# First two modulation pairs moved from VectorE dot products to TensorE matmuls, with new weight layout, staging buffers and a reordered opening section

A Trainium2 kernel in Tile, reviewed for correctness before it was run.

## The reference

~~~python
import math
import jax, jax.numpy as jnp
from jax import lax
import numpy as np
D_MODEL = 1024
BATCH = 1
SEQ = 2048
DEPTH = 1
D_MIX = D_MODEL
RET_WIDTH = D_MIX // 2
RET_HEADS = 8
RET_HEAD_DIM = RET_WIDTH // RET_HEADS
CONV_WIDTH = D_MIX - RET_WIDTH
CONV_GROUPS = 8
CONV_GROUP_DIM = CONV_WIDTH // CONV_GROUPS
SHORT_CONV_K = 3
CHUNK = 128
D_FF = 2816
FFN_CONV_K = 3
ROPE_BASE = 10000.0
EPS = 1e-6
N_MOD = 6
IN_COLS = 4 * RET_WIDTH + 3 * CONV_WIDTH
kernel_name = "hymba_retention_shortconv_convglu_adaln"
def rms_norm(x, g):
    xf = x.astype(jnp.float32)
    y = xf * lax.rsqrt(jnp.mean(xf * xf, axis=-1, keepdims=True) + EPS)
    return (y * g.astype(jnp.float32)).astype(x.dtype)
def group_rms_norm(x, g, n_groups):
    b, s, w = x.shape
    xf = x.astype(jnp.float32).reshape(b, s, n_groups, w // n_groups)
    xf = xf * lax.rsqrt(jnp.mean(xf * xf, axis=-1, keepdims=True) + EPS)
    return (xf.reshape(b, s, w) * g.astype(jnp.float32)).astype(x.dtype)
def modulate(h, shift, scale):
    return h * (1.0 + scale[:, None, :]) + shift[:, None, :]
def causal_dwconv(x, w):
    k = w.shape[0]
    s = x.shape[1]
    xp = jnp.pad(x, ((0, 0), (k - 1, 0), (0, 0)))
    y = xp[:, 0:s, :] * w[0]
    for j in range(1, k):
        y = y + xp[:, j:j + s, :] * w[j]
    return y
def rotary(x, positions):
    half = x.shape[-1] // 2
    inv_freq = ROPE_BASE ** (-jnp.arange(half, dtype=jnp.float32) / half)
    ang = positions.astype(jnp.float32)[..., None] * inv_freq
    cos = jnp.cos(ang)[:, :, None, :]
    sin = jnp.sin(ang)[:, :, None, :]
    xf = x.astype(jnp.float32)
    x1, x2 = xf[..., :half], xf[..., half:]
    return jnp.concatenate([x1 * cos - x2 * sin, x1 * sin + x2 * cos], axis=-1)
def retention_chunkwise(q, k, v):
    b, s, h, dh = q.shape
    nc = s // CHUNK
    log_gamma = jnp.log1p(-jnp.exp2(-5.0 - jnp.arange(h, dtype=jnp.float32)))
    q = q.reshape(b, nc, CHUNK, h, dh)
    k = k.reshape(b, nc, CHUNK, h, dh) * (dh ** -0.5)
    v = v.reshape(b, nc, CHUNK, h, dh)
    idx = jnp.arange(CHUNK, dtype=jnp.float32)
    rel = idx[:, None] - idx[None, :]
    decay_mask = jnp.where(rel[None] >= 0.0,
                           jnp.exp(jnp.maximum(rel, 0.0)[None] * log_gamma[:, None, None]),
                           0.0)
    scores = jnp.einsum('bnqhd,bnkhd->bnhqk', q, k) * decay_mask[None, None]
    y_inner = jnp.einsum('bnhqk,bnkhd->bnqhd', scores, v)
    zeta = jnp.exp((CHUNK - 1.0 - idx)[None, :] * log_gamma[:, None])
    kv_chunk = jnp.einsum('bnkhd,hk,bnkhe->bnhde', k, zeta, v)
    chunk_decay = jnp.exp(CHUNK * log_gamma)[None, :, None, None]
    def step(state, kv):
        return state * chunk_decay + kv, state
    init = jnp.zeros((b, h, dh, dh), dtype=jnp.float32)
    _, r_prev = lax.scan(step, init, jnp.moveaxis(kv_chunk, 1, 0))
    r_prev = jnp.moveaxis(r_prev, 0, 1)
    xi = jnp.exp((idx + 1.0)[None, :] * log_gamma[:, None])
    y_cross = jnp.einsum('bnqhd,bnhde,hq->bnqhe', q, r_prev, xi)
    return (y_inner + y_cross).reshape(b, s, h, dh)
def setup_inputs(seed: int = 0) -> dict:
    key = jax.random.key(seed)
    ks = jax.random.split(key, 20)
    f32 = jnp.float32
    d = D_MODEL
    def nrm(k, shape, scale):
        return jax.random.normal(k, shape, dtype=f32) * scale
    x = nrm(ks[0], (BATCH, SEQ, d), 1.0)
    c = nrm(ks[1], (BATCH, d), 1.0)
    positions = jnp.broadcast_to(jnp.arange(SEQ, dtype=jnp.int32)[None, :], (BATCH, SEQ))
    return {
        "x": x,
        "c": c,
        "positions": positions,
        "mod_w": nrm(ks[2], (DEPTH, d, N_MOD * d), 0.5 * d ** -0.5),
        "mod_b": nrm(ks[3], (DEPTH, N_MOD * d), 0.01),
        "norm1_g": 1.0 + nrm(ks[4], (DEPTH, d), 0.02),
        "w_in": nrm(ks[5], (DEPTH, d, IN_COLS), d ** -0.5),
        "ret_norm_g": 1.0 + nrm(ks[6], (DEPTH, RET_WIDTH), 0.02),
        "short_conv_w": nrm(ks[7], (DEPTH, SHORT_CONV_K, CONV_WIDTH), SHORT_CONV_K ** -0.5),
        "conv_norm_g": 1.0 + nrm(ks[8], (DEPTH, CONV_WIDTH), 0.02),
        "w_out": nrm(ks[9], (DEPTH, D_MIX, d), D_MIX ** -0.5),
        "norm2_g": 1.0 + nrm(ks[10], (DEPTH, d), 0.02),
        "w_up": nrm(ks[11], (DEPTH, d, 2 * D_FF), d ** -0.5),
        "ffn_conv_w": nrm(ks[12], (DEPTH, FFN_CONV_K, D_FF), FFN_CONV_K ** -0.5),
        "ffn_conv_b": nrm(ks[13], (DEPTH, D_FF), 0.01),
        "w_down": nrm(ks[14], (DEPTH, D_FF, d), D_FF ** -0.5),
        "final_mod_w": nrm(ks[15], (d, 2 * d), 0.5 * d ** -0.5),
        "final_mod_b": nrm(ks[16], (2 * d,), 0.01),
        "final_norm_g": 1.0 + nrm(ks[17], (d,), 0.02),
    }
def reference(x, c, positions, mod_w, mod_b, norm1_g, w_in, ret_norm_g, short_conv_w,
              conv_norm_g, w_out, norm2_g, w_up, ffn_conv_w, ffn_conv_b, w_down,
              final_mod_w, final_mod_b, final_norm_g):
    b, s, d = x.shape
    c_act = jax.nn.silu(c)
    for layer in range(DEPTH):
        mod = (c_act @ mod_w[layer] + mod_b[layer]).reshape(b, N_MOD, d)
        shift1, scale1, gate1 = mod[:, 0], mod[:, 1], mod[:, 2]
        shift2, scale2, gate2 = mod[:, 3], mod[:, 4], mod[:, 5]
        h = modulate(rms_norm(x, norm1_g[layer]), shift1, scale1)
        proj = h @ w_in[layer]
        q, k, v, g, cb, cc, cx = jnp.split(
            proj,
            [RET_WIDTH, 2 * RET_WIDTH, 3 * RET_WIDTH, 4 * RET_WIDTH,
             4 * RET_WIDTH + CONV_WIDTH, 4 * RET_WIDTH + 2 * CONV_WIDTH],
            axis=-1)
        q = rotary(q.reshape(b, s, RET_HEADS, RET_HEAD_DIM), positions)
        k = rotary(k.reshape(b, s, RET_HEADS, RET_HEAD_DIM), positions)
        v = v.reshape(b, s, RET_HEADS, RET_HEAD_DIM).astype(jnp.float32)
        y_ret = retention_chunkwise(q, k, v).reshape(b, s, RET_WIDTH).astype(x.dtype)
        y_ret = group_rms_norm(y_ret, ret_norm_g[layer], RET_HEADS) * jax.nn.silu(g)
        y_conv = cb * causal_dwconv(cc * cx, short_conv_w[layer])
        y_conv = group_rms_norm(y_conv, conv_norm_g[layer], CONV_GROUPS)
        mixed = jnp.concatenate([y_ret, y_conv], axis=-1) @ w_out[layer]
        x = x + gate1[:, None, :] * mixed
        h = modulate(rms_norm(x, norm2_g[layer]), shift2, scale2)
        up = h @ w_up[layer]
        a, val = up[..., :D_FF], up[..., D_FF:]
        a = causal_dwconv(a, ffn_conv_w[layer]) + ffn_conv_b[layer]
        ffn = (jax.nn.silu(a) * val) @ w_down[layer]
        x = x + gate2[:, None, :] * ffn
    fmod = (c_act @ final_mod_w + final_mod_b).reshape(b, 2, d)
    return modulate(rms_norm(x, final_norm_g), fmod[:, 0], fmod[:, 1])
_drawn_inputs = setup_inputs
def setup_inputs(seed=0):
    import zlib
    import numpy as np
    out = dict(_drawn_inputs(seed))
    spreads = {}
    factors = {'mod_b': 4.467,
     'norm1_g': 6.42,
     'ret_norm_g': 8.0,
     'conv_norm_g': 8.0,
     'norm2_g': 8.0,
     'ffn_conv_b': 8.0,
     'final_mod_b': 4.513,
     'final_norm_g': 3.021}
    for name, (base, spread) in spreads.items():
        noise = np.random.default_rng([zlib.crc32(name.encode()), seed]).standard_normal(out[name].shape)
        drawn = base * np.exp(spread * noise) if base else spread * noise
        out[name] = __import__('jax').numpy.asarray(drawn.astype(out[name].dtype))
    for name, factor in factors.items():
        out[name] = (out[name] * factor).astype(out[name].dtype)
    return out
~~~

## The kernel before

This version passed the check below.

Parts that the change does not touch are left out, as marked.

~~~python
from contextlib import ExitStack
import concourse.bass as bass
import concourse.tile as tile
from concourse import mybir
from concourse.masks import make_identity
from concourse._compat import with_exitstack
F32 = mybir.dt.float32
F32R = mybir.dt.float32r
I32 = mybir.dt.int32
AF = mybir.ActivationFunctionType
ALU = mybir.AluOpType
AX = mybir.AxisListType
D = 1024
SEQ = 2048
DFF = 2816
KC = D // 128
FC = DFF // 128
NB = 4
TB = 512
NPAIR = 4
EPS = 1e-6
SMALL = (("norm1_g", 8), ("norm2_g", 8), ("final_norm_g", 8), ("mod_b", 64), ("conv_norm_g", 4),
         ("ret_norm_g", 4), ("short_conv_w", 12), ("ffn_conv_w", 66), ("ffn_conv_b", 22), ("xi", 8),
         ("xi2", 8), ("ksc", 8), ("invf", 32), ("cdec", 4))
PI = 3.141592653589793
@with_exitstack
def hybrid_layer(ctx, tc, a):
    nc = tc.nc
    V, S, T, G = nc.vector, nc.scalar, nc.tensor, nc.gpsimd
    cst = ctx.enter_context(tc.tile_pool(name="cst", bufs=1))
    base, wts = ExitStack(), ExitStack()
    actp = base.enter_context(tc.tile_pool(name="actp", bufs=16))
    fo = base.enter_context(tc.tile_pool(name="fo", bufs=4))
    sp = wts.enter_context(tc.tile_pool(name="sp", bufs=7, side="right"))
    whlp = wts.enter_context(tc.tile_pool(name="whlp", bufs=4, side="right"))
    rawp = wts.enter_context(tc.tile_pool(name="rawp", bufs=3, side="right"))
    dram = ctx.enter_context(tc.tile_pool(name="dram", bufs=1, space=bass.MemoryType.DRAM))
    psp = ctx.enter_context(tc.tile_pool(name="psp", bufs=1, space=bass.MemoryType.PSUM))
    uid = [0]
    def nm(s):
        uid[0] += 1
        return f"{s}{uid[0]}"
    def ps_mm():
        return psp.tile([128, 512], F32, tag="mm", bufs=4, name=nm("mm"))
    def ps_tag(t):
        return psp.tile([128, 512], F32, tag=t, bufs=4 if t == "mm" else 1, name=nm(t))
    def ft_o():
        return fo.tile([128, 512], F32, tag="fo", name=nm("fo"))
    inner = [None]
    def ft():
        return inner[0].tile([128, 512], F32, tag="fi", name=nm("fi"))
    def new_ss():
        return fo.tile([128, 512], F32, tag="ss", bufs=2, name=nm("ss"))
    def small(n=8):
        return sp.tile([128, n], F32, tag="s", name=nm("s"))
# ... lines 56 to 64 left out
    def split_w(src):
        raw = rawp.tile([128, 1024], F32, tag="raw", name=nm("raw"))
        nc.sync.dma_start(raw, src)
        w = whlp.tile([128, 2, 1024], F32R, tag="w", name=nm("w"))
        S.copy(w[:, 0, :], raw)
        V.tensor_tensor(w[:, 1, :], raw, w[:, 0, :].bitcast(F32), op=ALU.subtract)
        return w
    OUT_ORDER = (2, 0, 1, 3)
# ... lines 73 to 88 left out
    def load_const(ap, shape, tag, dt=F32, pool=None, q=None):
        t = (pool or cst).tile(shape, dt, tag=tag, name=tag)
        (q or nc.gpsimd).dma_start(t, ap)
        return t
    cp = cst.tile([128, sum(n for _, n in SMALL)], F32, tag="cp", name="cp")
    nc.scalar.dma_start(cp, a["small"])
    off, sm = 0, {}
    for n, w in SMALL:
        sm[n] = cp[:, off : off + w]
        off += w
    n1g, n2g, fng, mb = (sm[n] for n in ("norm1_g", "norm2_g", "final_norm_g", "mod_b"))
    cng, rng, fcb, xi, xi2, ksc, invf, cdec = (sm[n] for n in ("conv_norm_g", "ret_norm_g", "ffn_conv_b", "xi",
                                                               "xi2", "ksc", "invf", "cdec"))
    scw = sm["short_conv_w"].rearrange("p (j t) -> p j t", t=3)
    fcw = sm["ffn_conv_w"].rearrange("p (j t) -> p j t", t=3)
    ones = cst.tile([128, 128], F32, tag="ones", name="ones")
    V.memset(ones, 1.0)
    ident = cst.tile([128, 128], F32, tag="ident", name="ident")
    make_identity(nc, ident)
    mod = cst.tile([128, 64], F32, tag="mod", name="mod")
    amul = cst.tile([128, 3, KC], F32, tag="amul", name="amul")
    pad = cst.tile([128, 64], F32, tag="pad", name="pad")
    G.memset(pad, 0.0)
    zero = cst.tile([128, 1], F32, tag="zero", name="zero")
    V.memset(zero, 0.0)
    eps = cst.tile([128, 1], F32, tag="eps", name="eps")
    V.memset(eps, EPS)
    SH = (0, 24, 48)
    def shift_of(s, k):
        return mod[:, SH[s] + 2 * k : SH[s] + 2 * k + 1]
    def gate_of(s, m):
        return mod[:, (16, 40)[s] + m : (16, 40)[s] + m + 1]
    def mod_pair(u, load):
        part = small(4)
        for q in range(4):
            raw = load(a["mod_w"][u, q])
            half = cact[:, 512 * (q % 2) : 512 * (q % 2 + 1)]
            V.scalar_tensor_tensor(raw, raw, 1.0, half, op0=ALU.mult, op1=ALU.mult, accum_out=part[:, q : q + 1])
        p3 = part.rearrange("p (a b) -> p a b", b=2)
        V.tensor_tensor(mod[:, 2 * u : 2 * u + 2], p3[:, :, 0], p3[:, :, 1], op=ALU.add)
        V.tensor_tensor(mod[:, 2 * u : 2 * u + 2], mod[:, 2 * u : 2 * u + 2], mb[:, 2 * u : 2 * u + 2], op=ALU.add)
        for s, g in enumerate((n1g, n2g, fng)):
            j = u - SH[s] // 2
            if 0 <= j < KC:
                V.scalar_tensor_tensor(amul[:, s, j : j + 1], mod[:, 2 * u + 1 : 2 * u + 2], 1.0, g[:, j : j + 1],
                                       op0=ALU.add, op1=ALU.mult)
    def part_sum(sel, x, tag, n=512):
        q = fo.tile([128, 2, 512], F32R, tag="q", bufs=1, name=nm("q"))[:, :, 0:n]
        split_act(q, x)
        ps = ps_tag(tag)[:, 0:n]
        for i in range(2):
            T.matmul(ps, sel, q[:, i, :], start=i == 0, stop=i == 1)
        return ps
    def col_rsqrt(ss, out, tag, tmp):
        ps = part_sum(onesr, ss, tag)
        v, t = tmp(), tmp()
        S.activation(v, ps, AF.Identity, bias=eps, scale=1.0 / D)
        rsqrt(v, out, t, True)
    def col_sum(ps, x, n, first, last):
        for c in range(n):
            T.matmul(ps[:, c : c + 1], x[:, 128 * c : 128 * (c + 1)], ones[:, 0:1], start=first,
                     stop=last and (first or c == n - 1))
    def row_rsqrt(ps, n, tag):
        v, r, t = small(n), small(n), small(n)
        V.tensor_scalar(v, ps[:, 0:n], 1.0 / D, EPS, op0=ALU.mult, op1=ALU.add)
        rsqrt(v, r, t)
        out = ps_tag(tag)
        for c in range(n):
            T.matmul(out[:, 128 * c : 128 * (c + 1)], r[:, c : c + 1].broadcast_to([128, 128]), ident,
# ... lines 158 to 169 left out
    def new_act():
        return actp.tile([128, 2, 512], F32R, tag="act", name=nm("act"))
    def shift_split(t, s, k):
        S.activation(t, t, AF.Identity, bias=shift_of(s, k), scale=amul[:, s, k : k + 1])
        h = new_act()
        split_act(h, t)
        return h
    def modulated(x, r, s, k, tmp):
        t = tmp()
        V.tensor_tensor(t, x, r, op=ALU.mult)
        return shift_split(t, s, k)
    def mm3(out, lhs, rhs, first, last, on=False):
        T.matmul(out, lhs[0], rhs[0], start=first, stop=False, skip_group_check=on)
        T.matmul(out, lhs[0], rhs[1], start=False, stop=False, skip_group_check=on)
        T.matmul(out, lhs[1], rhs[0], start=False, stop=last, skip_group_check=on)
    x1d = [[dram.tile([128, 512], F32, tag=f"x1_{b}_{m}", name=f"x1_{b}_{m}") for m in range(KC)]
           for b in range(NB)]
    r2d = [dram.tile([128, 512], F32, tag=f"r2_{b}", name=f"r2_{b}") for b in range(NB)]
    def xT(b, k):
        return a["x"][128 * k : 128 * (k + 1), TB * b : TB * (b + 1)]
    p1 = ExitStack()
    xp = p1.enter_context(tc.tile_pool(name="xp", bufs=4))
    kvg = p1.enter_context(tc.tile_pool(name="kvg", bufs=4))
    rp = p1.enter_context(tc.tile_pool(name="rp", bufs=1))
    c1 = p1.enter_context(tc.tile_pool(name="c1", bufs=1))
    pf = ExitStack()
    inner[0] = pf.enter_context(tc.tile_pool(name="fi", bufs=5, side="right"))
    cact = c1.tile([128, D], F32, tag="cact", name="cact")
    posi = load_const(a["positions"], [128, 16], "posi", I32, c1)
    warm_act = small(1)
    S.activation(warm_act, ones[:, 0:1], AF.Silu)
    xs0 = [kvg.tile([128, 512], F32, tag="kq"[k % 2], name=nm("x0")) for k in range(KC)]
    for k in range(KC):
        nc.sync.dma_start(xs0[k], xT(0, k))
    nc.sync.dma_start(cact, a["c"])
    posf = c1.tile([128, 16], F32, tag="posf", name="posf")
    def rope_tables(b):
        cs = slice(4 * b, 4 * b + 4)
        tmp = rp.tile([128, 2, 128], F32, tag="rope", name=nm("rope"))
        sinT, cosT = (rp.tile([128, 4, 32], F32, tag=t, bufs=2, name=nm(t)) for t in ("sin", "cos"))
        ang, kt = tmp[:, 0, :], tmp[:, 1, :]
        V.tensor_tensor(ang.rearrange("p (c i) -> p c i", i=32),
                        posf[:, cs].unsqueeze(2).broadcast_to([128, 4, 32]),
                        invf.unsqueeze(1).broadcast_to([128, 4, 32]), op=ALU.mult)
        magic = 12582912.0
        parts = two_pi_parts()
        for sc in (2.0 ** 20, 2.0 ** 10, 1.0):
            V.tensor_scalar(kt, ang, 1.0 / (sc * 2.0 * PI), magic, op0=ALU.mult, op1=ALU.add)
            V.tensor_scalar(kt, kt, magic, None, op0=ALU.subtract)
            for p in parts:
                V.scalar_tensor_tensor(ang, kt, -p * sc, ang, op0=ALU.mult, op1=ALU.add)
        lim = 3.1415925
        V.tensor_scalar(ang, ang, lim, -lim, op0=ALU.min, op1=ALU.max)
# ... lines 223 to 234 left out
    def rotary(ps, c, tag):
        sinT, cosT = rope
        dst = kvg.tile([128, 512], F32, tag=tag, name=nm(tag))
        cb = cosT[:, c : c + 1, :].unsqueeze(1).broadcast_to([128, 8, 2, 32])
        sb = sinT[:, c : c + 1, :].broadcast_to([128, 8, 32])
        m1, m2 = ft(), ft()
        p4, a4, b4, d4 = h4(ps), h4(m1), h4(m2), h4(dst)
        V.tensor_tensor(a4, p4, cb, op=ALU.mult)
# ... lines 243 to 247 left out
    def scaled_v(ps):
        vt = kvg.tile([128, 512], F32, tag="v", name=nm("v"))
        V.tensor_tensor(h3(vt), h3(ps), ksc.unsqueeze(2).broadcast_to([128, 8, 64]), op=ALU.mult)
        return vt
    def gate(ps):
        t = kvg.tile([128, 512], F32, tag="g", name=nm("g"))
        S.activation(t, ps, AF.Silu)
        return t
    def tok(h, k, t):
        return [h[k][:, i, 128 * t : 128 * (t + 1)] for i in range(2)]
    def proj_step(h, which, wt, ps):
        w = get_w("w_tok", which, wt)
        for t in range(4):
            for kk in range(2):
                k = 2 * wt + kk
                mm3(ps[t], tok(h, k, t), [w[:, i, 512 * kk : 512 * (kk + 1)] for i in range(2)],
                    k == 0, k == KC - 1)
    def proj_tok(h, which, between=None):
        ps = [ps_mm() for _ in range(4)]
# ... lines 267 to 271 left out
    def feat_mm(h, w):
        ps = ps_mm()
        for k in range(KC):
            mm3(ps, [w[:, i, 128 * k : 128 * (k + 1)] for i in range(2)],
                [h[k][:, i, :] for i in range(2)], k == 0, k == KC - 1)
        return ps
    state = [None]
    class Retention:
        def __init__(self, gc, kt, vt, qt, gt, mixed):
            self.gc, self.k, self.v, self.q, self.g, self.mixed = gc, kt, vt, qt, gt, mixed
        def turn(self):
            self.T = []
            for i, src in enumerate((self.k, self.q)):
                ps = ps_tag(f"sc{i}")
                for p in range(NPAIR):
                    s = slice(128 * p, 128 * (p + 1))
                    T.transpose(ps[:, s], src[:, s], ident)
                t = rp.tile([128, 4, 128], F32, tag="KQ"[i] + "T", name=nm("KQT"))
                S.copy(flat(t), ps)
                self.T.append(t)
        def scores(self):
            KT, QT = self.T
            self.P = []
            pss = [ps_tag(f"sc{e}") for e in range(2)]
            for p in range(NPAIR):
                for e in range(2):
                    T.matmul(pss[e][:, 128 * p : 128 * (p + 1)], KT[64 * e : 64 * e + 64, p, :],
                             QT[64 * e : 64 * e + 64, p, :], start=True, stop=True)
            for e, ps in enumerate(pss):
                pt = rp.tile([128, 4, 128], F32, tag=f"P{e}", name=nm("P"))
# ... lines 302 to 304 left out
        def values(self):
            y, old, QT, P = ps_tag("y"), state[0], self.T[1], self.P
            for p in range(NPAIR):
                if old is not None:
# ... lines 309 to 313 left out
            if self.gc < SEQ // 128 - 1:
                kv = ps_tag("misc")
                for p in range(NPAIR):
                    s = slice(128 * p, 128 * (p + 1))
# ... lines 318 to 320 left out
                for e in range(2):
                    d = slice(64 * e, 64 * e + 64)
                    dec = cdec[d, :].unsqueeze(2).broadcast_to([64, 4, 64])
                    if old is None:
                        V.tensor_tensor(new[d, :, d], kv3[d, :, d], dec, op=ALU.mult)
# ... lines 326 to 328 left out
                state[0] = new
            sq = ft()
            S.activation(sq, y, AF.Square)
            v, r, t = small(), small(), small()
            V.reduce_sum(v, h3(sq), axis=AX.X)
            V.tensor_tensor(v, v, xi2, op=ALU.mult)
            V.tensor_scalar(v, v, EPS, None, op0=ALU.add)
            rsqrt(v, r, t)
# ... lines 337 to 340 left out
        def back(self):
            ty = ps_tag("misc")
            for p in range(4):
                s = slice(128 * p, 128 * (p + 1))
                T.transpose(ty[:, s], self.y1[:, s], ident)
            c = self.gc % 4
            cs = slice(128 * c, 128 * (c + 1))
            for p in range(4):
                s = slice(128 * p, 128 * (p + 1))
                m = self.mixed[p]
                S.activation(m[:, 0, cs], ty[:, s], AF.Identity, bias=zero, scale=rng[:, p : p + 1])
                V.scalar_tensor_tensor(m[:, 1, cs], ty[:, s], rng[:, p : p + 1], m[:, 0, cs].bitcast(F32),
                                       op0=ALU.mult, op1=ALU.subtract)
    class Conv:
        def __init__(self, j, h, dst):
            self.j, self.h, self.dst = j, h, dst
        def c(self):
            ps = feat_mm(self.h, get_w("w_conv", self.j, 1))
            self.cs = ft()
            S.copy(self.cs, ps)
        def x(self):
            j = self.j
            ps = feat_mm(self.h, get_w("w_conv", j, 2))
            u = rp.tile([128, 514], F32, tag="u", name=nm("u"))
            V.tensor_copy(u[:, 0:2], uh[:, j, :])
            V.tensor_tensor(u[:, 2:514], self.cs, ps, op=ALU.mult)
            V.tensor_copy(uh[:, j, :], u[:, 512:514])
            self.cv = cv = ft()
            S.activation(cv, u[:, 0:512], AF.Identity, bias=zero, scale=scw[:, j, 0:1])
            V.scalar_tensor_tensor(cv, u[:, 1:513], scw[:, j, 1:2], cv, op0=ALU.mult, op1=ALU.add)
            V.scalar_tensor_tensor(cv, u[:, 2:514], scw[:, j, 2:3], cv, op0=ALU.mult, op1=ALU.add)
        def b(self):
            ps = feat_mm(self.h, get_w("w_conv", self.j, 0))
            V.tensor_tensor(self.cv, self.cv, ps, op=ALU.mult)
            S.activation(self.cs, self.cv, AF.Square)
        def norm(self):
            ps = part_sum(bonesr, self.cs, "misc")
            v, y, t = self.cs, ft_o(), ft_o()
            S.activation(v, ps, AF.Identity, bias=eps, scale=1.0 / 64)
            rsqrt(v, y, t, True)
            V.scalar_tensor_tensor(self.cv, self.cv, cng[:, self.j : self.j + 1], y, op0=ALU.mult, op1=ALU.mult)
            split_act(self.dst, self.cv)
    def out_proj(b, mixed, between):
        ss = new_ss()
        for mg in range(2):
            ps = [ps_tag(t) for t in (("mm",) * 4, ("sc0", "sc1", "y", "misc"))[mg]]
            xr = []
            for m in range(4):
                xr.append(fo.tile([128, 512], F32, tag="xr", name=nm("xr")))
# ... lines 390 to 403 left out
    def norm2(b, ss, tag="misc"):
        col_rsqrt(ss, ss, tag, ft_o)
        nc.gpsimd.dma_start(r2d[b], ss)
    def load_x(b, k):
        t = xp.tile([128, 512], F32, tag="x", name=nm("x"))
        nc.sync.dma_start(t, xT(b, k))
        return t
    mod_tag = [0]
    def load_mod0(src):
        mod_tag[0] += 1
        t = kvg.tile([128, 512], F32, tag="vg"[mod_tag[0] % 2], name=nm("mw"))
        nc.sync.dma_start(t, src)
        return t
    pv = [ps_mm() for _ in range(4)]
    with tc.manual_schedule():
        def warm(n):
            for k in range(n):
                T.matmul(pv[3], ones, xs0[k], start=True, stop=True)
        warm(4)
        ss0, r1 = new_ss(), new_ss()
        for k in range(KC):
            sq_add(ss0, xs0[k], k == 0, ft)
        S.activation(cact, cact, AF.Silu)
        cs = ps_tag("misc")
        col_sum(cs, ss0, 4, True, True)
        raw = rawp.tile([128, 1024], F32, tag="raw", name=nm("raw"))
        nc.sync.dma_start(raw, a["w_tok"][2, 0])
        w = whlp.tile([128, 2, 1024], F32R, tag="w", name=nm("w"))
        S.copy(w[:, 0, :], raw)
        warm(2)
        r1p = row_rsqrt(cs, 4, "y")
        warm(1)
        mod_pair(0, load_mod0)
        t0 = ft()
        V.tensor_tensor(t0, xs0[0], r1p, op=ALU.mult)
        warm(2)
        h0 = shift_split(t0, 0, 0)
        S.copy(r1, r1p)
        V.tensor_tensor(w[:, 1, :], raw, w[:, 0, :].bitcast(F32), op=ALU.subtract)
    made.append(w)
    taken[0] = 1
    ahead[0] = 1
    onesr = cst.tile([128, 128], F32R, tag="onesr", name="onesr")
    S.copy(onesr, ones)
    bonesr = cst.tile([128, 128], F32R, tag="bonesr", name="bonesr")
    G.memset(bonesr.bitcast(F32), 0.0)
    for i in range(2):
        S.copy(bonesr[64 * i : 64 * i + 64, 64 * i : 64 * i + 64], ones[0:64, 0:64])
    mod_pair(1, load_mod0)
    pk = [ps_tag(t) for t in ("sc0", "sc1", "y")]
    h, kw = [], []
    for k in range(KC):
        h.append(modulated(xs0[k], r1, 0, k, ft) if k > 0 else h0)
        if k % 2 == 0:
            wt = k // 2
            if k > 0:
                w = get_w("w_tok", 2, wt)
            raw = rawp.tile([128, 1024], F32, tag="raw", name=nm("raw"))
            nc.sync.dma_start(raw, a["w_tok"][1, wt])
            for kk in range(2):
                t = new_act()
                src = raw[:, 512 * kk : 512 * (kk + 1)]
                S.copy(t[:, 0, :], src)
                late_v = V.tensor_tensor(t[:, 1, :], src, t[:, 0, :].bitcast(F32), op=ALU.subtract)
                kw.append(t)
        for t in range(4):
            mm3(pv[t], tok(h, k, t), [w[:, i, 512 * (k % 2) : 512 * (k % 2 + 1)] for i in range(2)],
                k == 0, k == KC - 1)
        for t in range(3):
            mm3(pk[t], tok(h, k, t), [kw[k][:, i, :] for i in range(2)], k == 0, k == KC - 1)
        if k + 2 < KC:
            mod_pair(k + 2, load_mod0)
    ahead[0] = 2
    uh = cst.tile([128, 4, 2], F32, tag="uh", name="uh")
    G.memset(uh, 0.0)
    ah = cst.tile([128, FC, 2], F32, tag="ah", name="ah")
    G.memset(ah, 0.0)
    mask = load_const(a["mask"], [128, 128], "mask", F32, c1, nc.sync)
    states = [c1.tile([128, 4, 128], F32, tag=f"S{i}", name=f"S{i}") for i in range(2)]
    for t in states:
# ... lines 484 to 488 left out
    new_x = [lambda: xp.tile([128, 512], F32, tag="x", name=nm("x"))]
    def more_mod():
        def load(src):
            raw = new_x[0]()
            nc.sync.dma_start(raw, src)
            return raw
        mod_pair(mod_left.pop(0), load)
    ss2 = None
    def spread(norm, chunk, last=None):
# ... lines 498 to 501 left out
    for b in range(NB):
        if b == 0:
            vts = [scaled_v(p) for p in pv]
            pk.append(ps_mm())
            for k in range(KC):
                mm3(pk[3], tok(h, k, 3), [kw[k][:, i, :] for i in range(2)], k == 0, k == KC - 1)
        else:
            pv = [ps_mm() for _ in range(4)]
# ... lines 510 to 517 left out
        qts = [rotary(pq[c], c, "q") for c in range(4)]
        mixed = [new_act() for _ in range(8)]
        ret = [Retention(4 * b + c, kts[c], vts[c], qts[c], None, mixed) for c in range(4)]
        cv = [Conv(j, h, mixed[4 + j]) for j in range(4)]
# ... lines 522 to 533 left out
        for j in range(4):
# ... lines 535 to 548 left out
            if j == 0 and b + 1 < NB:
                ss1 = new_ss()
                for k in range(KC):
                    sq_add(ss1, load_x(b + 1, k), k == 0, ft_o)
            if j == 1 and b + 1 < NB:
# ... lines 554 to 562 left out
    act2 = p2.enter_context(tc.tile_pool(name="act2", bufs=4, reuse_waits="tile"))
    p3 = ExitStack()
    hx = p3.enter_context(tc.tile_pool(name="hx", bufs=1, reuse_waits="tile"))
    new_x[0] = ft
    gd = [[dram.tile([128, 512], F32, tag=f"g_{b}_{j}", name=f"g_{b}_{j}") for j in range(FC)] for b in range(NB)]
    NAMES = ("11", "21", "T2", "T1", "T3", "T4", "22")
    xd = {n: [dram.tile([128, 2, 512], F32, tag=f"x{n}_{i}", name=f"x{n}_{i}") for i in range(4)] for n in NAMES}
    def x_slot(n):
        if n[0] == "T" and n != "T4":
            return act2.tile([128, 2, 512], F32R, tag=n, name=nm("act"))
        return new_act()
    def split_into(dst, u):
        split_act(dst, u)
# ... lines 576 to 581 left out
    class Tokens:
# ... lines 583 to 588 left out
        def chunk(self, i):
            b, r = self.b, self.r
            h11 = h2_f32(b, i, r[0], ft(), nc.gpsimd)
            self.put("11", h11)
            h21 = h2_f32(b, i + 4, r[0], ft(), nc.gpsimd)
            self.put("21", h21)
            h12 = h2_f32(b + 1, i, r[1], ft(), nc.gpsimd)
            h22 = h2_f32(b + 1, i + 4, r[1], ft(), nc.gpsimd)
            V.tensor_tensor(h11, h12, h11, op=ALU.subtract)
            t2 = ft_o()
# ... lines 599 to 606 left out
        def late(self, i):
            self.put("T4", self.t4[i])
            self.put("22", h2_f32(self.b + 1, i + 4, self.r[1], ft(), nc.sync))
    class Ahead:
        def __init__(self, b, pool):
            self.b, self.pool = b, pool
        def tmp(self):
            return self.pool.tile([128, 512], F32, tag="xa", bufs=5, name=nm("xa"))
        def put(self, n, i, u):
            t = split_into(self.pool.tile([128, 2, 512], F32R, tag="xs", bufs=1, name=nm("xs")), u)
            nc.gpsimd.dma_start(xd[n][i], t.bitcast(F32))
        def steps(self):
            b, tmp = self.b, self.tmp
            for i in range(4):
                r = load_r2(b, tmp())
                h11 = h2_f32(b, i, r, tmp(), nc.sync)
                self.put("11", i, h11)
                yield
                h21 = h2_f32(b, i + 4, r, tmp(), nc.sync)
                self.put("21", i, h21)
                yield
                r = load_r2(b + 1, tmp())
                h12 = h2_f32(b + 1, i, r, tmp(), nc.sync)
                h22 = h2_f32(b + 1, i + 4, r, tmp(), nc.sync)
                self.put("22", i, h22)
                yield
# ... lines 633 to 644 left out
    def fetch(n, i, t):
        nc.sync.dma_start(t.bitcast(F32), xd[n][i])
        return t
    def load_r2(b, r):
        nc.sync.dma_start(r, r2d[b])
        return r
    def new_hx(tag, bufs):
        return hx.tile([128, 512], F32, tag=tag, bufs=bufs, name=nm("hx"))
    class Weights:
        def __init__(self, j):
            self.j = j
        def raw(self):
            self.wa, self.wv = (rawp.tile([128, 1024], F32, tag="raw", name=nm("raw")) for _ in range(2))
            nc.sync.dma_start(self.wa, a["w_up"][self.j])
            nc.sync.dma_start(self.wv, a["w_up"][FC + self.j])
        def new(self):
            return whlp.tile([128, 2, 1024], F32R, tag="w", name=nm("w"))
        def split(self, w, cs, src):
            S.copy(w[:, 0, cs], src)
            V.tensor_tensor(w[:, 1, cs], src, w[:, 0, cs].bitcast(F32), op=ALU.subtract)
        def one(self):
            self.a = self.new()
            self.split(self.a, slice(0, 1024), self.wa)
        def two(self):
            wa, wv = self.wa, self.wv
            lo, hi = slice(0, 512), slice(512, 1024)
            s12 = rawp.tile([128, 1024], F32, tag="raw", name=nm("raw"))
# ... lines 672 to 680 left out
        def three(self):
            self.c = fo.tile([128, 2, 512], F32R, tag="q", bufs=1, name=nm("q"))
# ... lines 683 to 685 left out
    ss2 = out_proj(3, mixed, spread(cv[3].norm, lambda k: tk.chunk(k) if k < 4 else None,
                                    {5: nxt.raw, 6: nxt.one, 7: nxt.two}))
    assert not mod_left
    nxt.three()
# ... lines 690 to 694 left out
    ap_ = p4.enter_context(tc.tile_pool(name="ap_", bufs=2, reuse_waits="tile"))
    pa_ = ExitStack()
    ahead_x = Ahead(2, pa_.enter_context(tc.tile_pool(name="xa", bufs=1, side="right", reuse_waits="tile")))
    def product(ps, w, c0, x, first):
        for i in range(4):
            cs = slice(c0 + 128 * i, c0 + 128 * (i + 1))
            mm3(ps, [w[:, q, cs] for q in range(2)], [x[i][:, q, :] for q in range(2)], first and i == 0, i == 3, True)
    class Up:
        def __init__(self, B, j, w, X):
            self.B, self.j, self.w, self.X = B, j, w, X
            self.tags = ("mm", "mm") if B == 0 and j == 0 else (("sc0", "y"), ("sc1", "misc"))[j % 2]
        def snap(self):
            t = ft_o() if self.n % 2 else fo.tile([128, 512], F32, tag="xr", name=nm("sn"))
# ... lines 708 to 710 left out
        def gate_branch(self, s, part, ps):
            j, at, o = self.j, self.at, 512 * s
            V.tensor_tensor(at[:, 2 + o : 514 + o], part, ps, op=ALU.add)
            cv = new_ss() if s == 0 else fo.tile([128, 512], F32, tag="xr", name=nm("cv"))
# ... lines 715 to 717 left out
            if s == 1:
                V.tensor_copy(ah[:, j, :], at[:, 512 + o : 514 + o])
            S.activation(cv, cv, AF.Silu)
            return cv
        def start(self):
            j, X, w = self.j, self.X, self.w
            self.n = 0
            self.at = ap_.tile([128, 1026], F32, tag="a", name=nm("a"))
            V.tensor_copy(self.at[:, 0:2], ah[:, j, :])
            self.pb, self.pg = (ps_tag(t) for t in self.tags)
            product(self.pb, w.a, 0, X["11"], True)
            s1 = self.snap()
# ... lines 730 to 750 left out
    for i in range(2 * FC):
        B, j = divmod(i, FC)
        if i == FC:
# ... lines 754 to 758 left out
            X = X2
# ... lines 760 to 765 left out
        if more:
            nxt.raw()
        if i == FC - 1:
            X2 = {n: [] for n in NAMES}
# ... lines 770 to 789 left out
        if i == 17:
            assert next(steps, 0) == 0
            pa_.close()
            act3 = pa_.enter_context(tc.tile_pool(name="act3", bufs=3, side="right", reuse_waits="tile"))
        if i == FC - 2:
            t3 = [fetch("T3", c, act3.tile([128, 2, 512], F32R, tag="T3", name=nm("act"))) for c in range(3)]
# ... lines 796 to 806 left out
    def pool(name, bufs):
        return dp.enter_context(tc.tile_pool(name=name, bufs=bufs, reuse_waits="tile"))
# ... lines 809 to 811 left out
    BANKS = ("mm", "mm", "mm", "mm", "sc0", "sc1", "y", "misc")
    LAG, END = 3, 4
    class Final:
        def __init__(self, t0, n):
            self.t0, self.n, self.acc = t0, n, []
            self.ss = new_ss()[:, 0:n]
        def evict(self, ps, m):
            t = accp.tile([128, 512], F32, tag="acc", name=nm("acc"))[:, 0 : self.n]
            b, o = divmod(self.t0, 512)
            nc.sync.dma_start(t, x1d[b][m][:, o : o + self.n])
            V.scalar_tensor_tensor(t, ps, gate_of(1, m), t, op0=ALU.mult, op1=ALU.add)
            self.acc.append(t)
# ... lines 824 to 830 left out
        def sq_last(self, tag):
            n = self.n // 128
            ps = ps_tag(tag)
            T.matmul(ps[:, 0:n], zeros, ones[:, 0:n], start=True, stop=False)
            col_sum(ps, self.ss, n, False, False)
            q = ft_o()[:, 0 : self.n]
            S.activation(q, self.acc[KC - 1], AF.Square)
            col_sum(ps, q, n, False, True)
            self.r = row_rsqrt(ps, n, "mm")[:, 0 : self.n]
        def store(self, r, m, dma, by_v=False):
            t = self.acc[m]
# ... lines 842 to 844 left out
            else:
                S.activation(t, t, AF.Identity, bias=shift_of(2, m), scale=amul[:, 2, m : m + 1])
            dma.dma_start(a["out"][128 * m : 128 * (m + 1), self.t0 : self.t0 + self.n], t)
        def out(self):
            n, ss = self.n, self.ss
            ps = part_sum(onesr, ss, BANKS[KC - 1], n)
            v, t = ft_o()[:, 0:n], ft_o()[:, 0:n]
            S.activation(v, ps, AF.Identity, bias=eps, scale=1.0 / D)
            rsqrt(v, ss, t, True)
            for m in range(KC):
                self.store(ss, m, nc.gpsimd)
    zeros = fo.tile([128, 512], F32, tag="zeros", bufs=1, name="zeros")[:, 0:128]
    V.memset(zeros, 0.0)
    gap.tile([128, 5632], F32, tag="gap", name="gap")
    prev = None
    for t0, n in ((0, 512), (512, 512), (1024, 512), (1536, 256), (1792, 256)):
        b, o = divmod(t0, 512)
        fin = Final(t0, n)
        ws, gs = {}, {}
        ps = [None] * KC
        def part(m, k):
            if k == 0:
                ps[m] = ps_tag(BANKS[m])[:, 0:n]
            mm3(ps[m], [ws[k][:, q, 128 * m : 128 * (m + 1)] for q in range(2)],
                [gs[k][:, q, 0:n] for q in range(2)], k == 0, k == FC - 1)
        for k in range(FC):
            ws[k] = split_w(a["w_down"][k])
            graw = grp.tile([128, 512], F32, tag="gr", name=nm("gr"))[:, 0:n]
            nc.sync.dma_start(graw, gd[b][k][:, o : o + n])
            gs[k] = gp.tile([128, 2, 512], F32R, tag="g", name=nm("g"))
            split_act(gs[k][:, :, 0:n], graw)
            for m in range(KC - 1):
                for kk in (k,) if k < FC - END else range(FC - END, FC) if k == FC - 1 else ():
                    part(m, kk)
# ... lines 879 to 883 left out
            if k >= LAG:
                part(KC - 1, k - LAG)
        for k in range(FC - LAG, FC):
            part(KC - 1, k)
        fin.evict(ps[KC - 1], KC - 1)
        if t0 + n < SEQ:
            fin.sq(KC - 1)
        prev = fin
    prev.sq_last("sc0")
    for m in range(KC):
        prev.store(prev.r, m, nc.gpsimd if m in (2, 5) else nc.sync, m % 3 == 2)
def _chunks(v, n):
    import numpy as np
    return np.ascontiguousarray(np.asarray(v).reshape(n, 128).T)
def two_pi_parts():
    import math
# ... lines 900 to 905 left out
        rest -= p
    return parts
def kernel(**inputs):
    import numpy as np
    import concourse.bacc as bacc
    from concourse.bass_utils import run_bass_kernel_spmd
    i = {k: np.asarray(v) for k, v in inputs.items()}
    f = np.float32
    cc = np.ascontiguousarray
    A, S = {}, {}
    A["x"] = cc(i["x"][0].T)
    A["c"] = cc(np.broadcast_to(i["c"][0], (128, D)))
    A["positions"] = _chunks(i["positions"][0], 16)
    pairs = ([((0, j), (1, j)) for j in range(8)] + [((2, j), (2, j + 1)) for j in range(0, 8, 2)]
             + [((3, j), (4, j)) for j in range(8)] + [((5, j), (5, j + 1)) for j in range(0, 8, 2)]
             + [((6, j), (7, j)) for j in range(8)])
    sel = np.array([[8 * g + j for g, j in p] for p in pairs])
    mw = np.concatenate([i["mod_w"][0], i["final_mod_w"]], axis=1).reshape(2, 512, 64, 128)
    A["mod_w"] = cc(mw[:, :, sel].transpose(2, 3, 0, 4, 1)).reshape(32, 4, 128, 512)
    mbv = np.concatenate([i["mod_b"][0], i["final_mod_b"]]).reshape(64, 128)
    S["mod_b"] = mbv[sel.reshape(-1)].T
    S["norm1_g"] = _chunks(i["norm1_g"][0], 8)
    S["norm2_g"] = _chunks(i["norm2_g"][0], 8)
    S["final_norm_g"] = _chunks(i["final_norm_g"], 8)
    w = i["w_in"][0]
    wt = w[:, :2048].reshape(4, 2, 128, 4, 512)
    A["w_tok"] = cc(wt.transpose(3, 0, 2, 1, 4)).reshape(4, 4, 128, 1024)
    wc = w[:, 2048:].reshape(8, 128, 3, 4, 128)
    A["w_conv"] = cc(wc.transpose(3, 2, 1, 0, 4)).reshape(4, 3, 128, 1024)
    S["ret_norm_g"] = _chunks(i["ret_norm_g"][0], 4)
    S["short_conv_w"] = cc(i["short_conv_w"][0].reshape(3, 4, 128).transpose(2, 1, 0))
    S["conv_norm_g"] = _chunks(i["conv_norm_g"][0], 4)
    wo = i["w_out"][0].reshape(4, 2, 128, 2, 512)
    A["w_out"] = cc(wo.transpose(3, 0, 2, 1, 4)).reshape(2, 4, 128, 1024)
    wu = i["w_up"][0].reshape(8, 128, 44, 128)
    A["w_up"] = cc(wu.transpose(2, 1, 0, 3)).reshape(44, 128, 1024)
    S["ffn_conv_w"] = cc(i["ffn_conv_w"][0].reshape(3, FC, 128).transpose(2, 1, 0))
    S["ffn_conv_b"] = _chunks(i["ffn_conv_b"][0], FC)
    A["w_down"] = cc(i["w_down"][0].reshape(FC, 128, 1024))
    gam = 1.0 - 2.0 ** (-5.0 - np.arange(8))
    t1 = np.arange(1, 129)[:, None]
    S["xi"] = (gam[None, :] ** t1).astype(f)
    S["xi2"] = (gam[None, :] ** (2 * t1) / 64.0).astype(f)
    S["ksc"] = (0.125 * gam[None, :] ** (-t1)).astype(f)
    S["cdec"] = np.repeat((gam ** 128).astype(f).reshape(4, 2).T, 64, axis=0)
    A["mask"] = np.triu(np.ones((128, 128), f))
    import jax.numpy as jnp
    invf = np.asarray(10000.0 ** (-jnp.arange(32, dtype=jnp.float32) / 32))
    S["invf"] = np.broadcast_to(invf, (128, 32))
    A["small"] = cc(np.concatenate([S[n].reshape(128, w_) for n, w_ in SMALL], axis=1))
    nc = bacc.Bacc("TRN2", target_bir_lowering=False, num_devices=1)
    arrays, aps = {}, {}
    for n, v in A.items():
        arrays[f"in_{n}"] = v
        aps[n] = nc.dram_tensor(f"in_{n}", v.shape, mybir.dt.from_np(v.dtype), kind="ExternalInput").ap()
    aps["out"] = nc.dram_tensor("out_0", (D, SEQ), F32, kind="ExternalOutput").ap()
    with tile.TileContext(nc) as tc:
        hybrid_layer(tc, aps)
    r = run_bass_kernel_spmd(nc, [arrays], core_ids=[0])
    return cc(r.results[0]["out_0"].T).reshape(1, SEQ, D)
~~~

## The change

The start of the kernel waits for the first shift and scale columns before the first normalised activation can be formed. This version computes modulation pairs 0 and 1 with fp32 matmuls of a re-laid weight block `mod_w0` against `silu(c)` held as a [128, 8] column tile, accumulating into four columns of one PSUM bank. The weights are staged in idle `act` slots, and the large broadcast load of `c` moves off the critical path because only pairs 2 to 31 still need it. Those pairs stay on VectorE and read a 30-row `mod_w`.

~~~diff
--- before.py
+++ after.py
@@ -20,9 +20,9 @@
 NPAIR = 4
 EPS = 1e-6
 SMALL = (("norm1_g", 8), ("norm2_g", 8), ("final_norm_g", 8), ("mod_b", 64), ("conv_norm_g", 4),
          ("ret_norm_g", 4), ("short_conv_w", 12), ("ffn_conv_w", 66), ("ffn_conv_b", 22), ("xi", 8),
-         ("xi2", 8), ("ksc", 8), ("invf", 32), ("cdec", 4))
+         ("xi2", 8), ("ksc", 8), ("invf", 32), ("cdec", 4), ("c8", 8))
 PI = 3.141592653589793
 @with_exitstack
 def hybrid_layer(ctx, tc, a):
     nc = tc.nc
@@ -106,9 +106,9 @@
     ident = cst.tile([128, 128], F32, tag="ident", name="ident")
     make_identity(nc, ident)
     mod = cst.tile([128, 64], F32, tag="mod", name="mod")
     amul = cst.tile([128, 3, KC], F32, tag="amul", name="amul")
-    pad = cst.tile([128, 64], F32, tag="pad", name="pad")
+    pad = cst.tile([128, 56], F32, tag="pad", name="pad")
     G.memset(pad, 0.0)
     zero = cst.tile([128, 1], F32, tag="zero", name="zero")
     V.memset(zero, 0.0)
     eps = cst.tile([128, 1], F32, tag="eps", name="eps")
@@ -120,13 +120,15 @@
         return mod[:, (16, 40)[s] + m : (16, 40)[s] + m + 1]
     def mod_pair(u, load):
         part = small(4)
         for q in range(4):
-            raw = load(a["mod_w"][u, q])
+            raw = load(a["mod_w"][u - 2, q])
             half = cact[:, 512 * (q % 2) : 512 * (q % 2 + 1)]
             V.scalar_tensor_tensor(raw, raw, 1.0, half, op0=ALU.mult, op1=ALU.mult, accum_out=part[:, q : q + 1])
         p3 = part.rearrange("p (a b) -> p a b", b=2)
         V.tensor_tensor(mod[:, 2 * u : 2 * u + 2], p3[:, :, 0], p3[:, :, 1], op=ALU.add)
+        mod_end(u)
+    def mod_end(u):
         V.tensor_tensor(mod[:, 2 * u : 2 * u + 2], mod[:, 2 * u : 2 * u + 2], mb[:, 2 * u : 2 * u + 2], op=ALU.add)
         for s, g in enumerate((n1g, n2g, fng)):
             j = u - SH[s] // 2
             if 0 <= j < KC:
@@ -195,14 +197,17 @@
     pf = ExitStack()
     inner[0] = pf.enter_context(tc.tile_pool(name="fi", bufs=5, side="right"))
     cact = c1.tile([128, D], F32, tag="cact", name="cact")
     posi = load_const(a["positions"], [128, 16], "posi", I32, c1)
+    c8 = small()
     warm_act = small(1)
     S.activation(warm_act, ones[:, 0:1], AF.Silu)
     xs0 = [kvg.tile([128, 512], F32, tag="kq"[k % 2], name=nm("x0")) for k in range(KC)]
     for k in range(KC):
         nc.sync.dma_start(xs0[k], xT(0, k))
-    nc.sync.dma_start(cact, a["c"])
+    mw0 = [new_act().rearrange("p a b -> p (a b)").bitcast(F32) for _ in range(4)]
+    for i in range(2):
+        nc.sync.dma_start(mw0[i], a["mod_w0"][i])
     posf = c1.tile([128, 16], F32, tag="posf", name="posf")
     def rope_tables(b):
         cs = slice(4 * b, 4 * b + 4)
         tmp = rp.tile([128, 2, 128], F32, tag="rope", name=nm("rope"))
@@ -418,29 +423,42 @@
     with tc.manual_schedule():
         def warm(n):
             for k in range(n):
                 T.matmul(pv[3], ones, xs0[k], start=True, stop=True)
+        mps = ps_tag("sc0")
+        def mod_mm(u):
+            for i in range(2 * u, 2 * u + 2):
+                for k in range(KC):
+                    T.matmul(mps[:, i : i + 1], mw0[i][:, 128 * k : 128 * (k + 1)], c8[:, k : k + 1],
+                             start=k == 0, stop=k == KC - 1)
+        def mod_out(u):
+            V.tensor_copy(mod[:, 2 * u : 2 * u + 2], mps[:, 2 * u : 2 * u + 2])
+            mod_end(u)
         warm(4)
         ss0, r1 = new_ss(), new_ss()
+        S.activation(c8, sm["c8"], AF.Silu)
         for k in range(KC):
             sq_add(ss0, xs0[k], k == 0, ft)
-        S.activation(cact, cact, AF.Silu)
         cs = ps_tag("misc")
         col_sum(cs, ss0, 4, True, True)
         raw = rawp.tile([128, 1024], F32, tag="raw", name=nm("raw"))
         nc.sync.dma_start(raw, a["w_tok"][2, 0])
+        for i in range(2, 4):
+            nc.sync.dma_start(mw0[i], a["mod_w0"][i])
+        nc.sync.dma_start(cact, a["c"])
+        mod_mm(0)
+        r1p = row_rsqrt(cs, 4, "y")
+        mod_out(0)
+        t0 = ft()
+        V.tensor_tensor(t0, xs0[0], r1p, op=ALU.mult)
+        h0 = shift_split(t0, 0, 0)
         w = whlp.tile([128, 2, 1024], F32R, tag="w", name=nm("w"))
         S.copy(w[:, 0, :], raw)
-        warm(2)
-        r1p = row_rsqrt(cs, 4, "y")
-        warm(1)
-        mod_pair(0, load_mod0)
-        t0 = ft()
-        V.tensor_tensor(t0, xs0[0], r1p, op=ALU.mult)
-        warm(2)
-        h0 = shift_split(t0, 0, 0)
         S.copy(r1, r1p)
         V.tensor_tensor(w[:, 1, :], raw, w[:, 0, :].bitcast(F32), op=ALU.subtract)
+        mod_mm(1)
+        mod_out(1)
+        S.activation(cact, cact, AF.Silu)
     made.append(w)
     taken[0] = 1
     ahead[0] = 1
     onesr = cst.tile([128, 128], F32R, tag="onesr", name="onesr")
@@ -448,9 +466,8 @@
     bonesr = cst.tile([128, 128], F32R, tag="bonesr", name="bonesr")
     G.memset(bonesr.bitcast(F32), 0.0)
     for i in range(2):
         S.copy(bonesr[64 * i : 64 * i + 64, 64 * i : 64 * i + 64], ones[0:64, 0:64])
-    mod_pair(1, load_mod0)
     pk = [ps_tag(t) for t in ("sc0", "sc1", "y")]
     h, kw = [], []
     for k in range(KC):
         h.append(modulated(xs0[k], r1, 0, k, ft) if k > 0 else h0)
@@ -920,9 +937,11 @@
              + [((3, j), (4, j)) for j in range(8)] + [((5, j), (5, j + 1)) for j in range(0, 8, 2)]
              + [((6, j), (7, j)) for j in range(8)])
     sel = np.array([[8 * g + j for g, j in p] for p in pairs])
     mw = np.concatenate([i["mod_w"][0], i["final_mod_w"]], axis=1).reshape(2, 512, 64, 128)
-    A["mod_w"] = cc(mw[:, :, sel].transpose(2, 3, 0, 4, 1)).reshape(32, 4, 128, 512)
+    A["mod_w"] = cc(mw[:, :, sel[2:]].transpose(2, 3, 0, 4, 1)).reshape(30, 4, 128, 512)
+    A["mod_w0"] = cc(mw.reshape(8, 128, 64, 128)[:, :, sel[:2].reshape(-1)].transpose(2, 1, 0, 3)).reshape(4, 128, 1024)
+    S["c8"] = _chunks(i["c"][0], 8)
     mbv = np.concatenate([i["mod_b"][0], i["final_mod_b"]]).reshape(64, 128)
     S["mod_b"] = mbv[sel.reshape(-1)].T
     S["norm1_g"] = _chunks(i["norm1_g"][0], 8)
     S["norm2_g"] = _chunks(i["norm2_g"][0], 8)
~~~

## The check

The check is the build for the chip, then a run in the instruction-level simulator with its race detector on. The run must end, and the outputs must be finite and agree with the reference within bounds. The ways it can end:

A. it passes
B. a data race: two accesses to the same memory (SBUF, PSUM or DRAM) that nothing orders, a PSUM bank conflict among them
C. a semaphore race: a wait that different increments can meet, or an increment or clear that is not ordered with a wait and can change what the wait sees
D. deadlock or hang: instructions wait on each other for ever, whether the build finds the cycle, the simulator stops, or the run times out
E. NaN or inf turns up in an output or on the way
F. wrong values: finite, but they differ from the reference by more than the check allows
G. a read of memory that was never written or still holds another tile's data, or an access out of bounds
H. the build refuses the kernel: no space, an operand or instruction that the hardware rules do not allow, or a check of the builder such as low-precision accumulation
I. the chip stops the program with an error

## The review, before the run

**Layout of the new operands.** `mw.reshape(8, 128, 64, 128)` splits the 1024 rows as 128k+p. Selecting four chunks and applying `transpose(2, 1, 0, 3)` gives `mod_w0[i][p, 128k+m]`. `_chunks(i["c"][0], 8)` gives `c8[p, k] = c[128k+p]`.

The matmul takes `mw0[i][:, 128 * k : 128 * (k + 1)]` as stationary and `c8[:, k : k + 1]` as moving. Summed over k, this is the full 1024-term dot product, 128 outputs on 128 partitions. `sel[:2].reshape(-1)` is 0, 8, 1, 9, so column i is shift or scale of chunk 0 or 1. That matches `mod[:, 2u : 2u+2]` and the bias order in `mb`.

**Remaining weights.** `sel[2:]` leaves 30 rows and `mod_pair` reads `u - 2`. The visible loop calls u = 2..7, and the rest come from `mod_left`, whose definition is not shown. If it holds 8..31 as the 32 pairs require, the index runs 0..29.

**PSUM accumulation.** `mps` is the `sc0` bank. Four groups of eight matmuls run one after another, `start=k == 0`, `stop=k == KC - 1`. The Trainium skill's PSUM page says a starting matmul clears written-bits over the whole bank but keeps the data. Column 0 therefore survives the start on column 1, and no group is open when another starts. `col_sum` already starts four columns of one bank in turn and reads all of them in `row_rsqrt`.

**PSUM ordering.** `mod_out(0)` reads columns 0 and 1, and `mod_mm(1)` later writes columns 2 and 3 of the same bank. The accesses are to one tile, and Tile orders same-bank pairs within a tensor. `pk[0]` takes `sc0` next, and its first write waits for the copy in `mod_out(1)`. `cs` is in `misc` and `r1p` in `y`, so neither shares the bank.

**The `act` slots.** There are 16. First writes go `mw0[0..3]`, `h0`, then `kw` and `h` tiles: 4 + 8 + 8 = 20. The seventeenth needs an `mw0` slot, whose last reader is `mod_mm(0)` or `mod_mm(1)` inside the manual section, before the projection loop. No slot waits on a later consumer.

**The `s` slots.** Seven exist. `warm_act`, `c8` and the three of `row_rsqrt` make five. `c8` is last read by `mod_mm(1)`, ahead of the first `part` from `mod_pair(2)`.

**Engine order in the manual section.** TensorE runs the warm matmuls, column sums, `mod_mm(0)`, the broadcast matmuls of `row_rsqrt`, then `mod_mm(1)`. VectorE runs the rsqrt, `mod_out(0)`, `t0`, its share of `h0`, the weight residual, then `mod_out(1)`. ScalarE makes `c8` before `mod_mm(0)` needs it. The wait from `mod_mm(1)` back to `mod_out(0)` points backwards in program order, so there is no cycle.

**Producers before consumers.** `shift_split(t0, 0, 0)` follows `mod_out(0)`, which writes both `mod` and `amul` through `mod_end`. `h[1]` uses pair 1 after the section. `cact` is loaded and passed through Silu before `mod_pair(2)`.

**Dtypes.** `mw0` is an F32R tile viewed as F32 for the DMA and the matmul, so there is no DMA cast and both operands are F32. `fetch` already writes F32R tiles through such a bitcast, and `col_sum` already issues fp32 matmuls with one moving column.

**Space.** `cp` grows from 256 to 264 columns and `pad` shrinks from 64 to 56, so `cst` is the same size. `c8` is appended last, so earlier slices keep their offsets. `pad` has no other visible user.

**Numerics.** fp32 products and sums over 1024 terms replace an fp32 VectorE dot product, with rounding of the same order.

**Least trusted place.** The reuse of the `sc0` bank across `mod_mm(0)`, `mod_out(0)`, `mod_mm(1)` and `mod_out(1)`, because it needs both data preserved across starts and same-bank ordering. Both are closed above.

Chances: A 93%, B 1%, C 0.5%, D 1.5%, E 0.5%, F 1.5%, G 0.5%, H 1%, I 0.5%.

Forecast: A

## The result

The version passed the check. It also gave the right result on a Trainium2 chip.

## Which parts matter

Each of these was run through the same check:

- the change without its part at lines 422 to 443 (from `warm(4)`) of the kernel before: was refused by the build ("IndexError: index -2 for dimension 0 is out of range [0, 30) for [30, 4, 128, 512]. Note bass does not support negative indexing. /   line 969, in kernel: hybrid_layer(tc, aps) /   line 441, in hybrid_layer: mod_pair(0, load_mod0)")

## Why

The version passed the check and gave the right result on a Trainium2 chip. One run with a part left out shows how two halves of the change depend on each other. The other points below rest on the code.

**Index shift and opening section.** `mod_w` now has 30 rows, and `mod_pair` reads `a["mod_w"][u - 2, q]`. That is valid only if pairs 0 and 1 no longer go through `mod_pair`. With the old opening section kept, the call `mod_pair(0, load_mod0)` asked for index -2 and the build refused it: "index -2 for dimension 0 is out of range [0, 30)". A shift too small by one would name the wrong weights for the remaining pairs and stay in range for all but the last, whose index 30 lies outside the same bound (not run).

**The `sc0` bank.** `mod_mm` builds four columns of one bank, each with `start=k == 0, stop=k == KC - 1`. The Trainium skill's PSUM page says that a starting matmul clears the written-bits of its whole bank, on the partitions it touches, but not the data. Here `i` is the outer loop and `k` the inner one, so each column finishes its eight matmuls before the next column's start. Columns 0 and 1 keep their sums. With `k` outside and `i` inside, each start at `k == 0` would clear the bits of the columns before it. Their matmuls at `k == 1` would then overwrite the first term, giving finite wrong values unless the simulator's group check refused it first (not run).

**Who reads and writes that bank.** VectorE reads columns 0 and 1 in `V.tensor_copy(mod[:, 2 * u : 2 * u + 2], mps[:, 2 * u : 2 * u + 2])`, and TensorE later writes columns 2 and 3. Both go through the one tile `mps`, so the scheduler serialises them. `mod_mm(1)` waits for `mod_out(0)`, which stands earlier, so no cycle forms. `pk[0]` takes `sc0` only after `mod_out(1)` has read it.

**Manual order.** Inside `tc.manual_schedule()` each engine keeps the written order. `mod_out(0)` comes before `h0 = shift_split(t0, 0, 0)`, which reads `mod` and `amul` for chunk 0. `S.activation(cact, cact, AF.Silu)` comes before the first remaining `mod_pair`, at the end of trip `k = 0`. Had `mod_out(0)` stood after `shift_split`, the activation would have read columns not yet written (not run).

**Staging slots.** The `act` tag has 16 slots. First writes run `mw0` (4), `h0` (5), `kw[0..1]` (7), `h[1]`, `h[2]` (9), `kw[2..3]` (11), `h[3]`, `h[4]` (13), `kw[4..5]` (15), `h[5]` (16). The seventeenth is `h[6]`, on trip `k = 6`. All readers of `mw0` are the matmuls of the manual section, ahead of that loop, so the slots come free without waiting on later work.

**Layout.** `mod_w0` puts row 128k+p at partition p, columns 128k onward, and `_chunks` puts c[128k+p] at `c8[p, k]`. Column i matches `sel[:2].reshape(-1)`, the order used for `mod_b`.

**Not settled.** No run isolates the bank order, the slot reuse, the shrunken `pad` or the matching growth of `SMALL`. The passing run shows only that they hold together. No timing is shown, so any gain in speed is open.

## On a chip

A simulator pass does not by itself show that the `sc0` bank is free of timing overlap on silicon: the Trainium skill's PSUM page says two engines meeting in one bank and quadrant are not stalled, but raise an error and can return wrong data. Here the chip run also gave the right result; how many times it ran is not shown.

## The review in hindsight

The forecast of A was right. The deciding step was the work on the `sc0` bank: "Column 0 therefore survives the start on column 1, and no group is open when another starts." It separated written-bits from data and checked the loop nesting, then followed the bank to its next owner, `pk[0]`. Naming this as the least trusted place was reasonable, since the layout and the visible indices can be closed by arithmetic alone.

The review also tied `u - 2` to the remaining callers and said what rested on the unseen `mod_left`. The left-out run bears on that point: the shifted index is refused while the opening section still calls `mod_pair(0, load_mod0)`.

The slot count ends at 20 first writes, which covers the borrowed tiles; the eight `mixed` tiles come later, as they did before the change. By then the `mw0` tiles have no readers left, and eight `h` plus eight `mixed` tiles fill the 16 slots once the `kw` tiles have had their last reader, the `pk[3]` matmuls. The conclusion is unaffected.

## What to carry to other kernels

When the first entries of an indexed weight array move to another path, check the shifted index against every caller that remains; a caller left behind was refused by the build here. When several accumulation groups, each with its own start, share one PSUM bank and quadrant, check that each group finishes before the next one starts, because a start clears the written-bits of the bank on the quadrants it writes though not its data. When idle slots of a tag are borrowed, count first writes until the slots run out and find the borrowed tiles' last readers.
